# A change to a kernel

A Trainium2 kernel in raw Bass. Each change is traced through the code before it is run; then its result is given, and at the end why.

## The inputs

From the reference program:

~~~python
D_MODEL = 2048
BATCH = 1
SEQ = 256
DEPTH = 2
N_MIXERS = 2
HEAD_DIM = 128
FOX_HEADS = D_MODEL // HEAD_DIM
DIFF_HEADS = D_MODEL // (2 * HEAD_DIM)
D_FF = 256 * ((8 * D_MODEL // 3 + 255) // 256)
CONV_WIDTH = 3
NUM_BUCKETS = 32
MAX_DISTANCE = 128
Q_BLOCK = 128
NORM_EPS = 1e-6
SUBLN_EPS = 1e-5
N_FOX = (DEPTH + 1) // 2
N_DIFF = DEPTH // 2
kernel_name = "hybrid_fox_diffattn_convffn"
_drawn_inputs = setup_inputs
def setup_inputs(seed: int = 0) -> dict:
    key = jax.random.key(seed)
    ks = jax.random.split(key, 20)
    n = jax.random.normal
    D, F = D_MODEL, D_FF
    return {
        "x": n(ks[0], (BATCH, SEQ, D), jnp.float32),
        "attn_norm": 1.0 + 0.02 * n(ks[1], (DEPTH, D), jnp.float32),
        "ffn_norm": 1.0 + 0.02 * n(ks[2], (DEPTH, D), jnp.float32),
        "final_norm": 1.0 + 0.02 * n(ks[3], (D,), jnp.float32),
        "fox_w_in": n(ks[4], (N_FOX, D, 4 * D + FOX_HEADS), jnp.float32) * D ** -0.5,
        "fox_b_f": jax.random.uniform(ks[5], (N_FOX, FOX_HEADS), jnp.float32, 1.0, 4.0),
        "fox_qk_norm": 1.0 + 0.02 * n(ks[6], (N_FOX, 2, HEAD_DIM), jnp.float32),
        "fox_w_out": n(ks[7], (N_FOX, D, D), jnp.float32) * D ** -0.5,
        "diff_w_in": n(ks[8], (N_DIFF, D, 3 * D), jnp.float32) * D ** -0.5,
        "diff_lambda": 0.1 * n(ks[9], (N_DIFF, 4, HEAD_DIM), jnp.float32),
        "diff_subln": 1.0 + 0.02 * n(ks[10], (N_DIFF, 2 * HEAD_DIM), jnp.float32),
        "diff_w_out": n(ks[11], (N_DIFF, D, D), jnp.float32) * D ** -0.5,
        "rel_bias": 0.5 * n(ks[12], (NUM_BUCKETS, DIFF_HEADS, 2), jnp.float32),
        "ffn_w_in": n(ks[13], (DEPTH, D, 2 * F), jnp.float32) * D ** -0.5,
        "ffn_conv_w": n(ks[14], (DEPTH, CONV_WIDTH, F), jnp.float32) * CONV_WIDTH ** -0.5,
        "ffn_conv_b": 0.02 * n(ks[15], (DEPTH, F), jnp.float32),
        "ffn_w_out": n(ks[16], (DEPTH, F, D), jnp.float32) * F ** -0.5,
    }
def setup_inputs(seed=0):
    import zlib
    import numpy as np
    out = dict(_drawn_inputs(seed))
    spreads = {}
    factors = {'attn_norm': 2.865,
     'final_norm': 2.94,
     'fox_qk_norm': 8.0,
     'diff_subln': 5.34,
     'ffn_conv_b': 3.455}
    for name, (base, spread) in spreads.items():
        noise = np.random.default_rng([zlib.crc32(name.encode()), seed]).standard_normal(out[name].shape)
        drawn = base * np.exp(spread * noise) if base else spread * noise
        out[name] = __import__('jax').numpy.asarray(drawn.astype(out[name].dtype))
    for name, factor in factors.items():
        out[name] = (out[name] * factor).astype(out[name].dtype)
    return out
~~~

## The kernel

This version passes the check below. Parts that the changes do not touch are left out, as marked.

~~~python
import math
from contextlib import ExitStack
import numpy as np
import concourse.bass as bass
import concourse.mybir as mybir
F32 = mybir.dt.float32
F32R = mybir.dt.float32r
ALU = mybir.AluOpType
ACT = mybir.ActivationFunctionType
AX = mybir.AxisListType
P = 128
SEQ = 256
TT = SEQ // P
D = 2048
DC = D // P
HEADS = D // P
F = 256 * ((8 * D // 3 + 255) // 256)
FC = F // P
# ... lines 19 to 21 left out
BLOCK = 256
UK = 4
RING = 4
PAIRS = D // BLOCK
D_SIZES = [UK] * (DC // UK)
OUT_UNITS = 12
F_SIZES = [UK] * (FC - 3 * OUT_UNITS) + [UK - 1] * (UK * OUT_UNITS - FC)
UD = len(D_SIZES)
assert sum(F_SIZES) == FC and len(F_SIZES) == OUT_UNITS and UD == RING and OUT_UNITS % RING == 0
SCORES = SEQ + P
# ... lines 32 to 34 left out
SCALE = P ** -0.5
LAMBDA_INIT = 0.8 - 0.6 * math.exp(-0.3 * 1)
LINE = SEQ + P
FFN_BLOCKS = F // BLOCK
FOX_UNITS, DIFF_UNITS, GU_UNITS = 4 * UD, 3 * UD, 2 * UD
U_FOX = 0
U_FOX_OUT = U_FOX + PAIRS * FOX_UNITS
U_GU = [U_FOX_OUT + PAIRS * UD]
U_DOWN = [U_GU[0] + FFN_BLOCKS * GU_UNITS]
U_DIFF = U_DOWN[0] + PAIRS * OUT_UNITS
U_DIFF_OUT = U_DIFF + PAIRS * DIFF_UNITS
U_GU.append(U_DIFF_OUT + PAIRS * UD)
U_DOWN.append(U_GU[1] + FFN_BLOCKS * GU_UNITS)
UNITS = U_DOWN[1] + PAIRS * OUT_UNITS
# ... lines 49 to 54 stand in the diff
FIRST_SPLITS = [1, 3, 4, 5]
VTILES = 1 + 2 * DEPTH
def v_conv(layer, tap):
    return VROWS * (1 + 2 * layer) + FC * tap
# ... lines 59 to 71 left out
def trunk(nc, x, attn_norm, ffn_norm, final_norm, fox_w_in, fox_b_f, fox_qk_norm, fox_w_out, diff_w_in, diff_lambda,
# ... lines 73 to 76 left out
    def sb(name, shape, dtype=F32, at=None):
        size = 4 * int(np.prod(shape[1:]))
        if at is None:
            at = top[0]
            top[0] += (size + 31) // 32 * 32
# ... lines 82 to 93 stand in the diff
    rstd = sb("rstd", [P, SEQ])
    rstd_col = sb("rstd_col", [P, TT])
# ... lines 96 to 99 left out
    mean_sq = sb("mean_sq", [P, 2, SEQ])
    small = sb("small", [P, 32])
# ... lines 102 to 109 stand in the diff
    q_raw = sb("q_raw", [P, 2, SEQ])
    k_raw = sb("k_raw", [P, 2, SEQ])
# ... lines 112 to 114 left out
    gate = sb("gate", [P, 2, SEQ])
# ... lines 116 to 124 left out
    values = sb("values", [P, TT, BLOCK])
    mask = sb("mask", [P, SCORES])
    c_col = sb("c_col", [P, TT, HEADS])
# ... lines 128 to 131 left out
    f_raw = sb("f_raw", [P, DC, HEADS])
    f_work = sb("f_work", [HEADS, 4, SEQ])
    table = sb("table", [BUCKETS + 1, LINE])
    rel = sb("rel", [BUCKETS + 1, HEADS])
# ... lines 136 to 143 stand in the diff
    region_top = max(attention_top, top[0])
    assert region_top <= nc.sbuf_usable_end, (region_top, nc.sbuf_usable_end)
    final_g = sb("final_g", [P, 2, SEQ], at=tokens_at + 4 * DC * SEQ)
    def pb(name, shape):
        return ctx.enter_context(nc.psum_tensor(name, shape, F32))
    acc = [pb("acc_even", [P, 2, 512]), pb("acc_odd", [P, 2, 512])]
# ... lines 150 to 153 left out
    def sem(name):
        return ctx.enter_context(nc.semaphore(name))
    landed = [sem(f"landed{s}") for s in range(RING)]
# ... lines 157 to 162 stand in the diff
    misc_landed = sem("misc_landed")
# ... lines 164 to 198 left out
    line_ready = sem("line_ready")
    line_stored = sem("line_stored")
# ... lines 201 to 229 left out
    g_ready = sem("g_ready")
# ... lines 231 to 234 left out
    up_ready = sem("up_ready")
    product = sem("product")
    hidden_hi_ready = sem("hidden_hi_ready")
    hidden_ready = sem("hidden_ready")
# ... lines 239 to 269 left out
        for layer in range(DEPTH):
# ... lines 271 to 282 left out
    def _(pool):
# ... lines 284 to 289 left out
        pool.memset(heads_hi[:, :, 0:P].bitcast(F32), 0.0).then_inc(f_zero, 1)
        pool.memset(heads_lo[:, :, 0:P].bitcast(F32), 0.0).then_inc(f_zero, 1)
# ... lines 292 to 302 left out
        pool.dma_start(line_dram.ap(), lines[:, :]).then_inc(line_stored, 16)
        pool.wait_ge(line_stored, 16)
# ... lines 305 to 308 left out
    @block.tensor
# ... lines 310 to 325 stand in the diff
            pe.wait_ge(lo_ready, RING + const + 1 + i * stride)
# ... lines 327 to 336 stand in the diff
            for m in range(2):
                mm = pe.matmul(sum_ps[:, 0:SEQ], ones[:, :], square_sum[:, m, :], start=(m == 0), stop=(m == 1))
            mm.then_inc(sums_ready, 1)
        def norm_column(stage):
            pe.wait_ge(rstd_ready, stage + 1)
            for t in range(TT):
                mm = pe.matmul(out_ps[:, t:t + 1], rstd[0:1, t * P:(t + 1) * P], ones[0:1, 0:1], start=True, stop=True)
            mm.then_inc(col_ready, 1)
        pe.wait_ge(x_landed, 16)
        def turn_x(b):
            if b >= 2:
                pe.wait_ge(x_updated, b - 1)
            for m in range(2):
                for t in range(TT):
                    mm = pe.transpose(score_ps[:, b % 2, m * SEQ + t * P:m * SEQ + (t + 1) * P],
                                      x_rows[:, t, (2 * b + m) * P:(2 * b + m + 1) * P], identity[:, :])
            mm.then_inc(x_t, 1)
# ... lines 354 to 371 left out
        def turn_probs(p, n, heads):
# ... lines 373 to 376 left out
            mm.then_inc(probs_turned, 1)
        def attend(p, n, heads):
            pe.wait_ge(probs_t_ready, p + 1 + n)
            for j in range(2):
# ... lines 381 to 383 left out
                mm = pe.matmul(out_ps[:, j * SEQ + P:(j + 1) * SEQ], values[:, 1, j * P:(j + 1) * P],
                               probs_t[:, src, SEQ:SCORES], start=False, stop=True)
            mm.then_inc(attended_ps, 1)
        def fox_pair(i, first):
            u = U_FOX
            if not first:
                fox_scores(i - 1)
            for j in range(UD):
                if first:
                    if j < UD - 1:
                        turn_x(2 * j + 2)
                        turn_x(2 * j + 3)
# ... lines 396 to 402 stand in the diff
                    pe.wait_ge(misc_landed, 48)
# ... lines 404 to 409 left out
                pe.wait_ge(line_ready, 1)
# ... lines 411 to 417 stand in the diff
                    if first:
                        pe.wait_ge(f_lo, 1)
                        pe.wait_ge(rstd_col_ready, 1)
                        for k in range(DC):
                            o = out_ps[:, 0:SEQ]
                            pe.matmul(o, heads_hi[:, k, 0:P], in_hi[:, k, :], start=(k == 0), stop=False)
                            pe.matmul(o, heads_hi[:, k, 0:P], in_lo[:, k, :], start=False, stop=False)
                            mm = pe.matmul(o, heads_lo[:, k, 0:P], in_hi[:, k, :], start=False, stop=(k == DC - 1))
                        mm.then_inc(f_mult, 1)
# ... lines 427 to 435 left out
                    attend(i - 1, 0, 2)
# ... lines 437 to 443 stand in the diff
                    pe.matmul(sum_ps[:, :], ones[:, :], squares[:, :, :].rearrange("p m t -> p (m t)"),
                              start=True, stop=True).then_inc(k_sums, 1)
            for j in range(UD):
                if j == 0:
                    pe.wait_ge(drained, B_FOX + 4 * i + 2)
                unit_tokens(u + 12 + j, i, FOX_UNITS, UK * j, UK, DC - 1, 1)
                if j == 0 and first:
                    pe.wait_ge(f_step, 5)
                    for t in range(TT):
                        mm = pe.transpose(out_ps[:, t * HEADS:(t + 1) * HEADS], f_work[:, 3, t * P:(t + 1) * P],
                                          identity[0:HEADS, 0:HEADS])
                    mm.then_inc(f_t, 1)
# ... lines 456 to 458 left out
        def attention_out(u, blocks_drained, in0, stage, turned, last_pair):
            def two_blocks(i, first):
                for b in range(2):
                    for j in range(UD):
                        if j == 0 and first:
                            pe.wait_ge(drained, blocks_drained)
                        elif j == 0:
                            pe.wait_ge(x_updated, PAIRS * stage + 2 * i + b - 1)
                        if first and b == 0:
# ... lines 468 to 470 left out
                                turn_probs(PAIRS - 1, in0, turned)
# ... lines 472 to 478 stand in the diff
        def fox_last():
# ... lines 480 to 482 left out
        def feed_forward(layer):
            stage = 1 + 2 * layer
            def hidden_block(i, first):
                for g in range(2):
                    for j in range(UD):
                        if j == 0 and first:
                            pe.wait_ge(x_updated, PAIRS * stage + PAIRS - 1 + g)
                        elif j == 0:
# ... lines 491 to 497 stand in the diff
            with pe.Fori(1, FFN_BLOCKS) as i:
                hidden_block(i, False)
            def two_blocks(i, last):
                for b in range(2):
                    k = 0
                    for j, nk in enumerate(F_SIZES):
                        if j == 0 and isinstance(i, int):
                            pe.wait_ge((g_ready, up_ready)[b], FFN_BLOCKS * (layer + 1))
                        elif j == 0:
# ... lines 507 to 514 stand in the diff
                                final_turn(2 * i)
                            elif not isinstance(i, int):
# ... lines 517 to 520 left out
        def final_turn(n):
            pe.wait_ge(final_scaled, n + 1)
            for t in range(TT):
                for m in range(2):
                    mm = pe.transpose(out_ps[:, t * BLOCK + m * P:t * BLOCK + (m + 1) * P],
                                      final_g[:, m, t * P:(t + 1) * P], identity[:, :])
            mm.then_inc(final_t, 1)
        feed_forward(0)
        def diff_scores(p):
            pe.wait_ge(drained, B_DIFF + 3 * p + 2)
            for j in range(2):
                for q, keys, o in ((1, SEQ, 0), (0, P, SEQ)):
                    mm = pe.matmul(score_ps[:, j, o:o + keys], q_raw[:, j, q * P:(q + 1) * P], k_raw[:, j, 0:keys],
                                   start=True, stop=True)
            mm.then_inc(scores_done, 1)
        def subln_sums(p):
            pe.wait_ge(sub_squared, p + 1)
            for m in range(2):
                mm = pe.matmul(sum_ps[:, 0:SEQ], ones[:, :], squares[:, m, :], start=(m == 0), stop=(m == 1))
            mm.then_inc(sub_sums, 1)
        def diff_head(i, first):
            u = U_DIFF
            if not first:
                diff_scores(i - 1)
            for j in range(UD):
                if j == 0 and first:
                    pe.wait_ge(x_updated, PAIRS * 2 + PAIRS - 1)
                elif j == 0:
# ... lines 549 to 555 stand in the diff
                if j == 0 and first:
# ... lines 557 to 563 stand in the diff
                    turn_probs(i - 1, PAIRS, 1)
                if j == 2 and not first:
                    attend(i - 1, PAIRS, 1)
            for j in range(UD):
                if j == 0:
                    pe.wait_ge(drained, B_DIFF + 3 * i + 1)
                unit_tokens(u + 8 + j, i, DIFF_UNITS, UK * j, UK, DC - 1, 0)
# ... lines 571 to 586 left out
    def _(act):
# ... lines 588 to 597 left out
        for layer in range(DEPTH):
            taps = ffn_conv_w[layer].rearrange("w (c p) -> (w c) p", p=P)
            act.dma_start(vector_rows[0:2 * FC, 1 + 2 * layer, :], taps[0:2 * FC, :]).then_inc(rows_landed, 16)
            act.dma_start(vector_rows[0:FC, 2 + 2 * layer, :], taps[2 * FC:3 * FC, :]).then_inc(rows_landed, 16)
# ... lines 602 to 609 left out
        def split(const, i, stride, nk):
            s = const % RING
# ... lines 612 to 617 stand in the diff
            act.activation(log, mean, ACT.Ln).then_inc(sems["log"], 1)
            act.wait_ge(sems["log"], count)
# ... lines 620 to 622 left out
        def norm(stage):
            guess_rstd(token_norm, stage + 1, 1)
        def residual_pair(stage, b, g_column):
            act.wait_ge(x_updated, PAIRS * stage + 1 + b)
            act.wait_ge(sum_updated, (PAIRS + 1) * stage + 1 + b)
            act.activation(squares[:, :, :], residual[:, bass.ds(2 * b, 2), :], ACT.Square).then_inc(squared, 1)
            for m in range(2):
                ins = act.activation(in_hi[:, bass.ds(2 * b + m, 1), :], residual[:, bass.ds(2 * b + m, 1), :],
                                     ACT.Copy, scale=vectors[:, bass.ds(2 * b + (g_column + m), 1)])
            ins.then_inc(in_hi_ready, 1)
# ... lines 633 to 639 left out
        act.activation(small[:, 2:4], acc[1][:, 1, 0:2], ACT.Exp).then_inc(lam_exp, 1)
        act.wait_ge(misc_landed, 48)
        act.wait_ge(f_zero, 2)
        act.activation(heads_hi[:, :, 0:HEADS], f_raw[:, :, :], ACT.Copy).then_inc(f_hi, 1)
        def exponents(p, n):
            act.wait_ge(max_done, p + 1 + n)
            for j in range(2):
                act.activation(expd[:, j, 0:SEQ], logits[:, j, 0:SEQ], ACT.Exp, bias=neg_max[:, j:j + 1],
                               accum_out=exp_sum[:, j:j + 1])
                ins = act.activation(expd[:, j, SEQ:SCORES], logits[:, j, SEQ:SCORES], ACT.Exp,
                                     bias=neg_max[:, 2 + j:3 + j], accum_out=exp_sum[:, 2 + j:3 + j])
            ins.then_inc(exp_done, 1)
        def copy_probs(p, n, heads):
            act.wait_ge(probs_turned, p + 1 + n)
            act.activation(probs_t[:, 0:heads, :], score_ps[:, 0:heads, 0:SCORES], ACT.Copy).then_inc(probs_t_ready, 1)
        def heads_part(p, n):
            act.wait_ge(attended_done, p + 1 + n)
            act.activation(heads_hi[:, bass.ds(2 * p, 2), :], attended[:, :, :], ACT.Copy).then_inc(heads_hi_ready, 1)
# ... lines 658 to 663 stand in the diff
                    exponents(i - 1, 0)
                if j == 4:
                    act.wait_ge(drained, B_FOX + 1 + 4 * i)
                    act.activation(squares[:, :, :], q_raw[:, :, :], ACT.Square).then_inc(q_squared, 1)
# ... lines 668 to 673 left out
                if j == 8:
                    act.wait_ge(drained, B_FOX + 2 + 4 * i)
                    act.activation(squares[:, :, :], k_raw[:, :, :], ACT.Square).then_inc(k_squared, 1)
# ... lines 677 to 714 left out
        def feed_forward(layer):
            stage = 1 + 2 * layer
            n0 = FFN_BLOCKS * layer
# ... lines 718 to 723 stand in the diff
                    if j == 4:
                        act.wait_ge(g_ready, n0 + 1 + i)
                        for m in range(2):
                            ins = act.activation(conv[:, m, :], g_pad[:, m, 0:SEQ], ACT.Copy,
                                                 scale=vectors[:, bass.ds(2 * i + (v_conv(layer, 0) + m), 1)])
                        ins.then_inc(tap0, 1)
                    if j == 6:
                        act.wait_ge(tap2, n0 + 1 + i)
                        for m in range(2):
                            ins = act.activation(conv[:, m, :], conv[:, m, :], ACT.Gelu,
                                                 bias=vectors[:, bass.ds(2 * i + (v_conv(layer, 3) + m), 1)])
# ... lines 735 to 740 stand in the diff
            act.preload_act_table_set("natural_log_exp_and_others")
            def two_blocks(i, last):
                for b in range(2):
                    for j in range(OUT_UNITS):
                        if not (last and b == 1 and j >= OUT_UNITS - RING):
                            split(U_DOWN[layer] + RING + b * OUT_UNITS + j, i, 2 * OUT_UNITS,
                                  F_SIZES[(j + RING) % OUT_UNITS])
                    if layer < DEPTH - 1:
                        residual_pair(stage + 1, 2 * i + b, V_ATTN + DC * (layer + 1))
# ... lines 750 to 758 left out
        def final_pair(n):
# ... lines 760 to 763 left out
            for m in range(2):
                ins = act.activation(final_g[:, m, :], residual[:, bass.ds(2 * n + m, 1), :].rearrange("p a t -> p (a t)"),
                                     ACT.Copy, scale=vectors[:, bass.ds(2 * n + (V_FINAL + m), 1)])
            ins.then_inc(final_scaled, 1)
# ... lines 768 to 772 left out
            guess_rstd(sub_norm_sems, p + 1, 1)
# ... lines 774 to 779 stand in the diff
                    if j == 0:
# ... lines 781 to 811 left out
    def _(dve):
# ... lines 813 to 819 left out
        def two_wide(row):
            return row[:, None, :].to_broadcast((P, 2, SEQ))
        def residual_pair(stage, b, g_column, update):
            update(b).then_inc(x_updated, 1)
            finish_pair(stage, b, g_column)
        def finish_pair(stage, b, g_column):
            n = PAIRS * stage
            dve.wait_ge(squared, n + 1 + b)
            dve.wait_ge(sum_updated, (PAIRS + 1) * stage + 1 + b)
            dve.tensor_tensor(square_sum[:, :, :], square_sum[:, :, :], squares[:, :, :], ALU.add)\
               .then_inc(sum_updated, 1)
            if g_column is None:
# ... lines 832 to 834 left out
            for m in range(2):
                chunk = bass.ds(2 * b + m, 1)
                ins = dve.scalar_tensor_tensor(in_lo[:, chunk, :], residual[:, chunk, :],
# ... lines 838 to 847 stand in the diff
            dve.tensor_scalar(mean_sq[:, 0:wide, :], sums, 1.0 / n, epsilon, ALU.mult, ALU.add)\
               .then_inc(sems["mean"], 1)
        def finish_rstd(sems, count, dst, wide, done):
            sq, mean, first = (t[:, 0:wide, :] for t in (logs, mean_sq, guess))
            dve.wait_ge(sems["guess_sq"], count)
            dve.scalar_tensor_tensor(mean, sq, -0.5, mean, ALU.mult, ALU.mult).then_inc(sems["half"], 1)
            dve.wait_ge(sems["half"], count)
            dve.scalar_tensor_tensor(dst, mean, 1.5, first, ALU.add, ALU.mult).then_inc(done, 1)
            dve.wait_ge(done, count)
        def norm(stage):
            dve.wait_ge(sums_ready, stage + 1)
            dve.memset(square_sum[:, :, :], 0.0).then_inc(sum_updated, 1)
            take_mean(token_norm, 1, D, NORM_EPS)
            finish_rstd(token_norm, stage + 1, rstd[:, None, :], 1, rstd_ready)
# ... lines 862 to 873 stand in the diff
            dve.wait_ge(x_t, b + 1)
# ... lines 875 to 879 left out
        dve.tensor_copy(vectors[:, :], acc[1][:, 0, 0:VTILES * VROWS]).then_inc(vectors_ready, 1)
        dve.wait_ge(vectors_ready, 1)
        lam = vectors[:, V_LAM:V_LAM + 4].rearrange("p (a b) -> p a b", b=2)
        dve.tensor_tensor(small[:, 0:2], lam[:, :, 0], lam[:, :, 1], ALU.mult).then_inc(lam_prod, 1)
        dve.tensor_scalar(scaled[:, 0:1], vectors[:, V_QK:V_QK + 1], SCALE, None, ALU.mult).then_inc(scaled_ready, 1)
# ... lines 885 to 920 left out
        def fox_probs(p):
            inverse(p, 0)
            for j in range(2):
                for t, lo, hi in ((1, 0, SEQ), (0, SEQ, SCORES)):
                    s = j + 2 * (1 - t)
                    ins = dve.tensor_scalar(probs[:, j, lo:hi], expd[:, j, lo:hi], inv_sum[:, s:s + 1], None, ALU.mult)
            ins.then_inc(probs_done, 1)
        def fox_attended(p):
            dve.wait_ge(attended_ps, p + 1)
            dve.wait_ge(gate_ready, p + 1)
            dve.tensor_tensor(attended[:, :, :], out_ps[:, :].rearrange("p (m t) -> p m t", m=2), gate_sig[:, :, :],
                              ALU.mult).then_inc(attended_done, 1)
        def heads_part(p, n):
            dve.wait_ge(heads_hi_ready, p + 1 + n)
            dve.tensor_tensor(heads_lo[:, bass.ds(2 * p, 2), :], attended[:, :, :],
                              heads_hi[:, bass.ds(2 * p, 2), :].bitcast(F32), ALU.subtract).then_inc(heads_ready, 1)
        def fox_pair(i, first):
            if not first:
                fox_logits(i - 1)
            for j in range(FOX_UNITS):
                split(U_FOX + RING + j, i, FOX_UNITS, UK)
                if j == 2 and not first:
                    fox_probs(i - 1)
# ... lines 944 to 950 stand in the diff
                    dve.wait_ge(q_sums, i + 1)
                    take_mean(q_norm_sems, 2, P, NORM_EPS)
                if j == 10:
# ... lines 954 to 960 stand in the diff
                        dve.tensor_tensor(f_work[:, 3, :], out_ps[0:HEADS, 0:SEQ], rstd[0:HEADS, :], ALU.mult)\
                           .then_inc(f_step, 1)
                        dve.wait_ge(f_step, 1)
                        dve.tensor_scalar(f_work[:, 0, :], f_work[:, 3, :], small[0:HEADS, 8:9], None, ALU.add)\
# ... lines 965 to 968 left out
                    dve.scalar_tensor_tensor(q_norm[:, :, :], q_raw[:, :, :], scaled[:, 0:1], head_rstd[:, :, :],
                                             ALU.mult, ALU.mult).then_inc(q_ready, 1)
                if j == 9 and not first:
                    heads_part(i - 1, 0)
                if j == 10 and first:
# ... lines 974 to 979 left out
                    dve.wait_ge(f_step, 4)
# ... lines 981 to 987 stand in the diff
                if j == 12 and first:
                    dve.wait_ge(f_step, 5)
                    dve.scalar_tensor_tensor(
                        neg_c[:, :, :], f_work[:, 3, :][:, None, :].to_broadcast((HEADS, HEADS, SEQ)), -1.0,
                        identity[0:HEADS, 0:HEADS][:, :, None].to_broadcast((HEADS, HEADS, SEQ)),
                        ALU.mult, ALU.mult).then_inc(c_ready, 1)
                if j == 13:
                    if first:
                        dve.wait_ge(f_t, 1)
                        dve.tensor_copy(c_col[:, :, :], out_ps[:, 0:TT * HEADS].rearrange("p (t h) -> p t h", t=TT))\
                           .then_inc(c_ready, 1)
                    dve.wait_ge(gate_exped, i + 1)
                    dve.tensor_scalar(gate_exp[:, :, :], gate_exp[:, :, :], 1.0, None, ALU.add).then_inc(gate_step, 1)
# ... lines 1001 to 1007 stand in the diff
        def attention_out(u, stage, g_column, first_extra):
            def two_blocks(i, first):
                if first:
                    first_extra(None)
                for b in range(2):
                    for j in range(UD):
                        split(u + RING + b * UD + j, i, 2 * UD, UK)
# ... lines 1015 to 1021 stand in the diff
        def fox_last(j):
            if j is None:
# ... lines 1024 to 1030 left out
        def feed_forward(layer):
            stage = 1 + 2 * layer
            n0 = FFN_BLOCKS * layer
            dve.wait_ge(line_stored, 16)
            dve.memset(g_pad[:, :, 0:2], 0.0).then_inc(pad_zero, 1)
            def hidden_block(i, first):
                for j in range(GU_UNITS):
                    split(U_GU[layer] + RING + j, i, GU_UNITS, UK)
# ... lines 1039 to 1045 stand in the diff
                            for m in range(2):
                                ins = dve.scalar_tensor_tensor(
                                    conv[:, m, :], g_pad[:, m, tap:tap + SEQ],
                                    vectors[:, bass.ds(2 * i + (v_conv(layer, tap) + m), 1)], conv[:, m, :],
                                    ALU.mult, ALU.add)
                            ins.then_inc(done, 1)
# ... lines 1052 to 1058 stand in the diff
                dve.wait_ge(hidden_hi_ready, n0 + 1 + i)
                dve.tensor_tensor(hidden_lo[:, bass.ds(2 * i, 2), :], up[:, :, :],
                                  hidden_hi[:, bass.ds(2 * i, 2), :].bitcast(F32), ALU.subtract)\
                   .then_inc(hidden_ready, 1)
            hidden_block(0, True)
            with dve.Fori(1, FFN_BLOCKS) as i:
                hidden_block(i, False)
            def two_blocks(i, last):
                for b in range(2):
                    for j in range(OUT_UNITS):
                        if not (last and b == 1 and j >= OUT_UNITS - RING):
                            split(U_DOWN[layer] + RING + b * OUT_UNITS + j, i, 2 * OUT_UNITS,
                                  F_SIZES[(j + RING) % OUT_UNITS])
                        if layer == DEPTH - 1 and j == 4:
                            if b == 1:
                                final_copy(2 * i)
                            elif not (isinstance(i, int) and i == 0):
# ... lines 1076 to 1082 stand in the diff
                    two_blocks(i, False)
            else:
# ... lines 1085 to 1087 left out
        def final_copy(n):
            dve.wait_ge(final_t, n + 1)
            dve.tensor_copy(token_major[:, :, bass.ds(n * BLOCK, BLOCK)],
                            out_ps[:, :].rearrange("p (t c) -> p t c", t=TT)).then_inc(final_copied, 1)
        feed_forward(0)
        def diff_logits(p):
            dve.wait_ge(scores_done, PAIRS + 1 + p)
            dve.wait_ge(bias_landed, 16 + 16 * p)
            for j in range(2):
                for lo, hi in ((0, SEQ), (SEQ, SCORES)):
                    ins = dve.scalar_tensor_tensor(logits[:, j, lo:hi], score_ps[:, j, lo:hi], SCALE,
                                                   bias_tile[:, j, hi - lo - 1::-1], ALU.mult, ALU.add)
            ins.then_inc(logits_done, 1)
            maxima(p, PAIRS)
        def diff_probs(p):
# ... lines 1103 to 1113 left out
            ins.then_inc(probs_done, 1)
# ... lines 1115 to 1120 left out
        def diff_subln(p):
            finish_rstd(sub_norm_sems, p + 1, head_rstd[:, 0:1, :], 1, sub_rstd)
            for m in range(2):
                ins = dve.scalar_tensor_tensor(attended[:, m, :], attended[:, m, :], scaled[:, 1 + m:2 + m],
                                               head_rstd[:, 0, :], ALU.mult, ALU.mult)
            ins.then_inc(attended_done, 1)
        def diff_head(i, first):
            if not first:
                diff_logits(i - 1)
# ... lines 1130 to 1136 stand in the diff
                        diff_probs(i - 1)
                    if j == 7:
                        diff_copy(i - 1)
                    if j == 10:
                        diff_mean(i - 1)
# ... lines 1142 to 1152 stand in the diff
        diff_head(0, True)
        with dve.Fori(1, PAIRS) as i:
# ... lines 1155 to 1177 left out
def kernel(**inputs):
# ... lines 1179 to 1182 left out
    for name in _INS + ["buckets"]:
        a = bucket_table() if name == "buckets" else np.ascontiguousarray(inputs[name])
        arrays[f"in_{name}_dram"] = a
        args.append(nc.dram_tensor(f"in_{name}_dram", a.shape, mybir.dt.from_np(a.dtype), kind="ExternalInput").ap())
    args.append(nc.dram_tensor("out_0_dram", (1, SEQ, D), F32, kind="ExternalOutput").ap())
# ... lines 1188 to 1190 left out
~~~

## The check

Each version is built for the chip and then run in the instruction-level simulator with its race detector on. The run must end, and the outputs must be finite and agree with the reference within bounds. A version can fail by a data race, a semaphore race, a deadlock, NaN or inf, wrong values, a read of memory that it has not written, or a refusal by the build. The simulator fills memory that was never written with NaN and refuses most reads of bytes that still belong to an earlier tile. The race detector takes semaphore waits and drains, with what follows from them, as order. Queue order serves between TensorE's matmuls and transposes, except in the row-tile case below; on another engine it does not order a compute instruction's write after an earlier compute instruction's read, whatever the distance. It also counts as data races, when nothing orders them, two engines on one PSUM bank and 32-partition quadrant, reads included; two matmuls from different row tiles of one tiling mode into one bank and quadrant; and two Pool instructions in which different Q7 cores both read or both write the same 16 partitions, the cores being counted from each operand's start partition. A wait on an engine's compute instruction covers its earlier compute instructions. Most reads of SBUF or PSUM bytes last written under another tensor's name are refused, padding included.

## Change 1, to the kernel above

~~~diff
--- before.py
+++ after.py
@@ -49,6 +49,10 @@
 B_FOX = 0
 B_DIFF = B_FOX + 4 * PAIRS
 B_ALL = B_DIFF + 3 * PAIRS
+X_FOX = 0
+X_GU = [X_FOX + 3 * PAIRS]
+X_DIFF = X_GU[0] + 2 * FFN_BLOCKS
+X_GU.append(X_DIFF + 2 * PAIRS)
 V_ATTN, V_FFN, V_FINAL, V_QK, V_SUBLN, V_LAM = 0, 2 * DC, 4 * DC, 5 * DC, 5 * DC + 2, 5 * DC + 4
 VROWS = V_LAM + 4
 assert 2 * FC == VROWS
@@ -82,12 +86,12 @@
         return nc.alloc_sbuf_tensor_at(name, shape, dtype, offset=at)
     residual = sb("residual", [P, DC, SEQ])
     tokens_at = top[0]
-    in_hi = sb("in_hi", [P, DC, SEQ], F32R)
-    in_lo = sb("in_lo", [P, DC, SEQ], F32R)
+    in_hl = sb("in_hl", [P, DC, 2, SEQ], F32R)
     token_major = sb("token_major", [P, TT, D], at=tokens_at)
     raw = sb("raw", [P, RING, UK, BLOCK])
-    w_hi = sb("w_hi", [P, RING, UK, BLOCK], F32R)
-    w_lo = sb("w_lo", [P, RING, UK, BLOCK], F32R)
+    w_hl = sb("w_hl", [P, RING, UK, 2, BLOCK], F32R)
+    in_hi, in_lo = in_hl[:, :, 0, :], in_hl[:, :, 1, :]
+    w_hi, w_lo = w_hl[:, :, :, 0, :], w_hl[:, :, :, 1, :]
     vectors = sb("vectors", [P, VTILES * VROWS])
     identity = sb("identity", [P, P])
     ones = sb("ones", [P, P])
@@ -102,8 +106,8 @@
     scaled = sb("scaled", [P, 4])
     bias_tile = sb("bias_tile", [P, 2, SEQ])
     region = top[0]
-    heads_hi = sb("heads_hi", [P, DC, SEQ], F32R)
-    heads_lo = sb("heads_lo", [P, DC, SEQ], F32R)
+    heads_hl = sb("heads_hl", [P, DC, 2, SEQ], F32R)
+    heads_hi, heads_lo = heads_hl[:, :, 0, :], heads_hl[:, :, 1, :]
     rows16_at = top[0]
     x_rows = sb("x_rows", [P, TT, D])
     neg_c = sb("neg_c", [HEADS, HEADS, SEQ], at=rows16_at)
@@ -136,8 +140,8 @@
     lines = sb("lines", [HEADS, LINE])
     attention_top = top[0]
     top[0] = region
-    hidden_hi = sb("hidden_hi", [P, FC, SEQ], F32R)
-    hidden_lo = sb("hidden_lo", [P, FC, SEQ], F32R)
+    hidden_hl = sb("hidden_hl", [P, FC, 2, SEQ], F32R)
+    hidden_hi, hidden_lo = hidden_hl[:, :, 0, :], hidden_hl[:, :, 1, :]
     g_pad = sb("g_pad", [P, 2, SEQ + 2])
     conv = sb("conv", [P, 2, SEQ])
     up = sb("up", [P, 2, SEQ])
@@ -157,6 +161,10 @@
     hi_ready = sem("hi_ready")
     lo_ready = sem("lo_ready")
     multiplied = sem("multiplied")
+    cross_ready = sem("cross_ready")
+    summed = sem("summed")
+    half_added = sem("half_added")
+    values_half = sem("values_half")
     drained = sem("drained")
     rows_landed = sem("rows_landed")
     x_landed = sem("x_landed")
@@ -310,16 +318,16 @@
     def _(pe):
         pe.sem_inc(multiplied, RING)
         pe.wait_ge(const_ready, 3)
-        def unit_features(const, i, stride, k0, nk, last_k, x_hi, x_lo, bank):
+        def unit_features(const, i, stride, k0, nk, last_k, x_hl, bank):
             s = const % RING
             pe.wait_ge(lo_ready, RING + const + 1 + i * stride)
             for m in range(2):
                 for kk in range(nk):
                     k, c = k0 + kk, slice(m * P, (m + 1) * P)
-                    o = acc[bank][:, m, 0:SEQ]
-                    pe.matmul(o, w_hi[:, s, kk, c], x_hi[:, k, :], start=(k == 0), stop=False)
-                    pe.matmul(o, w_hi[:, s, kk, c], x_lo[:, k, :], start=False, stop=False)
-                    mm = pe.matmul(o, w_lo[:, s, kk, c], x_hi[:, k, :], start=False, stop=(k == last_k))
+                    pe.matmul(acc[bank][:, m, :], w_hi[:, s, kk, c], x_hl[:, k, :, :].rearrange("p a t -> p (a t)"),
+                              start=(k == 0), stop=False, skip_group_check=True)
+                    mm = pe.matmul(acc[bank][:, m, SEQ:2 * SEQ], w_lo[:, s, kk, c], x_hl[:, k, 0, :],
+                                   start=False, stop=(k == last_k), skip_group_check=True)
             mm.then_inc(multiplied, 1)
         def unit_tokens(const, i, stride, k0, nk, last_k, bank):
             s = const % RING
@@ -327,10 +335,10 @@
             for t in range(TT):
                 for kk in range(nk):
                     k, c = k0 + kk, slice(t * P, (t + 1) * P)
-                    o = acc[bank][:, t, 0:BLOCK]
-                    pe.matmul(o, in_hi[:, k, c], w_hi[:, s, kk, :], start=(k == 0), stop=False)
-                    pe.matmul(o, in_hi[:, k, c], w_lo[:, s, kk, :], start=False, stop=False)
-                    mm = pe.matmul(o, in_lo[:, k, c], w_hi[:, s, kk, :], start=False, stop=(k == last_k))
+                    pe.matmul(acc[bank][:, t, :], in_hi[:, k, c], w_hl[:, s, kk, :, :].rearrange("p a n -> p (a n)"),
+                              start=(k == 0), stop=False, skip_group_check=True)
+                    mm = pe.matmul(acc[bank][:, t, BLOCK:2 * BLOCK], in_lo[:, k, c], w_hi[:, s, kk, :],
+                                   start=False, stop=(k == last_k), skip_group_check=True)
             mm.then_inc(multiplied, 1)
         def norm_sums(stage):
             pe.wait_ge(sum_updated, (PAIRS + 1) * (stage + 1))
@@ -396,7 +404,7 @@
                     pe.wait_ge(in_ready, 2 * j + 2)
                 elif j == 0:
                     pe.wait_ge(drained, B_FOX + 4 * i - 1)
-                unit_features(u + j, i, FOX_UNITS, UK * j, UK, DC - 1, in_hi, in_lo, 0)
+                unit_features(u + j, i, FOX_UNITS, UK * j, UK, DC - 1, in_hl, 0)
                 if first and j == 1:
                     pe.wait_ge(lam_prod, 1)
                     pe.matmul(acc[1][:, 1, 0:2], ones[:, :], small[:, 0:2], start=True, stop=True).then_inc(lam_sum, 1)
@@ -411,7 +419,7 @@
             for j in range(UD):
                 if j == 0 and not first:
                     pe.wait_ge(drained, B_FOX + 4 * i)
-                unit_features(u + 4 + j, i, FOX_UNITS, UK * j, UK, DC - 1, in_hi, in_lo, 1)
+                unit_features(u + 4 + j, i, FOX_UNITS, UK * j, UK, DC - 1, in_hl, 1)
                 if j == 0 and first:
                     norm_column(0)
                 if j == (1 if first else 0):
@@ -437,7 +445,7 @@
             for j in range(UD):
                 if j == 0:
                     pe.wait_ge(drained, B_FOX + 4 * i + 1)
-                unit_features(u + 8 + j, i, FOX_UNITS, UK * j, UK, DC - 1, in_hi, in_lo, 0)
+                unit_features(u + 8 + j, i, FOX_UNITS, UK * j, UK, DC - 1, in_hl, 0)
                 if j == 1:
                     pe.wait_ge(k_squared, i + 1)
                     pe.wait_ge(q_norm_sems["mean"], i + 1)
@@ -472,7 +480,7 @@
                             if j == UD - 1:
                                 last_pair()
                                 pe.wait_ge(heads_ready, in0 + PAIRS)
-                        unit_features(u + b * UD + j, i, 2 * UD, UK * j, UK, DC - 1, heads_hi, heads_lo, b)
+                        unit_features(u + b * UD + j, i, 2 * UD, UK * j, UK, DC - 1, heads_hl, b)
             two_blocks(0, True)
             with pe.Fori(1, PAIRS // 2) as i:
                 two_blocks(i, False)
@@ -491,7 +499,7 @@
                             pe.wait_ge((g_ready, up_ready)[g], FFN_BLOCKS * layer + i)
                         if first and g == 0:
                             pe.wait_ge(in_ready, PAIRS * stage + 2 * j + 2)
-                        unit_features(U_GU[layer] + g * UD + j, i, GU_UNITS, UK * j, UK, DC - 1, in_hi, in_lo, g)
+                        unit_features(U_GU[layer] + g * UD + j, i, GU_UNITS, UK * j, UK, DC - 1, in_hl, g)
                     if first and g == 0:
                         norm_sums(stage)
             hidden_block(0, True)
@@ -507,8 +515,8 @@
                             pe.wait_ge(x_updated, PAIRS * (stage + 1) + 2 * i + b - 1)
                         if b == 0 and isinstance(i, int):
                             pe.wait_ge(hidden_ready, FFN_BLOCKS * layer + (k + nk + 1) // 2)
-                        unit_features(U_DOWN[layer] + b * OUT_UNITS + j, i, 2 * OUT_UNITS, k, nk, FC - 1, hidden_hi,
-                                      hidden_lo, b)
+                        unit_features(U_DOWN[layer] + b * OUT_UNITS + j, i, 2 * OUT_UNITS, k, nk, FC - 1, hidden_hl,
+                                      b)
                         k += nk
                         if layer == DEPTH - 1 and j == 3:
                             if b == 1:
@@ -549,7 +557,7 @@
                     pe.wait_ge(drained, B_DIFF + 3 * i)
                 if first:
                     pe.wait_ge(in_ready, PAIRS * 2 + 2 * j + 2)
-                unit_features(u + j, i, DIFF_UNITS, UK * j, UK, DC - 1, in_hi, in_lo, 0)
+                unit_features(u + j, i, DIFF_UNITS, UK * j, UK, DC - 1, in_hl, 0)
             if first:
                 norm_sums(2)
             for j in range(UD):
@@ -557,7 +565,7 @@
                     pe.wait_ge(x_updated, PAIRS * 2 + PAIRS)
                 elif j == 0:
                     pe.wait_ge(drained, B_DIFF + 3 * i - 1)
-                unit_features(u + 4 + j, i, DIFF_UNITS, UK * j, UK, DC - 1, in_hi, in_lo, 1)
+                unit_features(u + 4 + j, i, DIFF_UNITS, UK * j, UK, DC - 1, in_hl, 1)
                 if j == 0 and first:
                     norm_column(2)
                 if j == 0 and not first:
@@ -612,6 +620,9 @@
             act.wait_ge(landed[s], 16 * (const // RING + 1) + i * (16 * stride // RING))
             act.wait_ge(multiplied, const + 1 + i * stride)
             act.activation(w_hi[:, s, 0:nk, :], raw[:, s, 0:nk, :], ACT.Copy).then_inc(hi_ready, 1)
+        def copy_cross(const, i, stride, units_done, dst, bank):
+            act.wait_ge(multiplied, units_done)
+            act.activation(dst, acc[bank][:, :, SEQ:2 * SEQ], ACT.Copy).then_inc(cross_ready, 1)
         def guess_rstd(sems, count, wide):
             log, first, mean = (t[:, 0:wide, :] for t in (logs, guess, mean_sq))
             act.wait_ge(sems["mean"], count)
@@ -658,6 +669,10 @@
         def fox_pair(i, first):
             for j in range(FOX_UNITS):
                 split(U_FOX + RING + j, i, FOX_UNITS, UK)
+                if j in (3, 7, 11):
+                    n = j // UD
+                    copy_cross(X_FOX + n, i, 3, RING + U_FOX + j + 1 + i * FOX_UNITS,
+                               (q_raw, k_raw, gate)[n][:, :, :], n % 2)
                 if first and j == 3:
                     norm(0)
                 if j == 0 and not first:
@@ -718,6 +733,14 @@
             def hidden_block(i, first):
                 for j in range(GU_UNITS):
                     split(U_GU[layer] + RING + j, i, GU_UNITS, UK)
+                    if j == 3:
+                        copy_cross(X_GU[layer], i, 2, RING + U_GU[layer] + UD + i * GU_UNITS,
+                                   g_pad[:, :, 2:2 + SEQ], 0)
+                    if j == 7:
+                        if not first:
+                            act.wait_ge(hidden_ready, n0 + i)
+                        copy_cross(X_GU[layer] + 1, i, 2, RING + U_GU[layer] + 2 * UD + i * GU_UNITS,
+                                   up[:, :, :], 1)
                     if first and j == 3:
                         norm(stage)
                         act.preload_act_table_set("gelu_and_others")
@@ -735,6 +758,7 @@
                         ins.then_inc(gelu_done, 1)
                 act.wait_ge(product, n0 + 1 + i)
                 act.activation(hidden_hi[:, bass.ds(2 * i, 2), :], up[:, :, :], ACT.Copy).then_inc(hidden_hi_ready, 1)
+            act.wait_ge(line_stored, 16)
             hidden_block(0, True)
             with act.Fori(1, FFN_BLOCKS) as i:
                 hidden_block(i, False)
@@ -774,6 +798,9 @@
         def diff_head(i, first):
             for j in range(DIFF_UNITS):
                 split(U_DIFF + RING + j, i, DIFF_UNITS, UK)
+                if j in (3, 7):
+                    n = j // UD
+                    copy_cross(X_DIFF + n, i, 2, RING + U_DIFF + j + 1 + i * DIFF_UNITS, (q_raw, k_raw)[n][:, :, :], n)
                 if first and j == 3:
                     norm(2)
                 if not first:
@@ -838,10 +865,12 @@
                                                vectors[:, bass.ds(2 * b + (g_column + m), 1)],
                                                in_hi[:, chunk, :].bitcast(F32), ALU.mult, ALU.subtract)
             ins.then_inc(in_ready, 1)
-        def add_block(bank):
+        def add_block(bank, stage):
             def update(b):
                 pair = residual[:, bass.ds(2 * b, 2), :]
-                return dve.tensor_tensor(pair, pair, acc[bank][:, :, 0:SEQ], ALU.add)
+                dve.tensor_tensor(pair, pair, acc[bank][:, :, 0:SEQ], ALU.add).then_inc(half_added, 1)
+                dve.wait_ge(half_added, PAIRS * (stage - 1) + 1 + b)
+                return dve.tensor_tensor(pair, pair, acc[bank][:, :, SEQ:2 * SEQ], ALU.add)
             return update
         def take_mean(sems, wide, n, epsilon):
             sums = sum_ps[:, 0:wide * SEQ].rearrange("p (m t) -> p m t", m=wide)
@@ -862,12 +891,20 @@
         def norm_column(n):
             dve.wait_ge(col_ready, n)
             dve.tensor_copy(rstd_col[:, :], out_ps[:, 0:TT]).then_inc(rstd_col_ready, 1)
-        def scale_block(dst, bank):
-            return dve.tensor_tensor(dst, acc[bank][:, :, 0:SEQ], two_wide(rstd), ALU.mult)
-        def drain_values(bank, column_count):
+        def scale_block(const, i, stride, dst, bank):
+            dve.wait_ge(cross_ready, const + 1 + i * stride)
+            dve.tensor_tensor(dst, acc[bank][:, :, 0:SEQ], dst, ALU.add).then_inc(summed, 1)
+            dve.wait_ge(summed, const + 1 + i * stride)
+            return dve.tensor_tensor(dst, dst, two_wide(rstd), ALU.mult)
+        def drain_values(p, n, bank, column_count):
             dve.wait_ge(rstd_col_ready, column_count)
             for t in range(TT):
                 ins = dve.tensor_scalar(values[:, t, :], acc[bank][:, t, 0:BLOCK], rstd_col[:, t:t + 1], None, ALU.mult)
+            ins.then_inc(values_half, 1)
+            dve.wait_ge(values_half, p + 1 + n)
+            for t in range(TT):
+                ins = dve.scalar_tensor_tensor(values[:, t, :], acc[bank][:, t, BLOCK:2 * BLOCK],
+                                               rstd_col[:, t:t + 1], values[:, t, :], ALU.mult, ALU.add)
             ins.then_inc(drained, 1)
         dve.memset(square_sum[:, :, :], 0.0).then_inc(sum_updated, 1)
         def take_x(b):
@@ -944,7 +981,7 @@
                 if j == 3:
                     if first:
                         norm(0)
-                    scale_block(q_raw[:, :, :], 0).then_inc(drained, 1)
+                    scale_block(X_FOX, i, 3, q_raw[:, :, :], 0).then_inc(drained, 1)
                 if j == 4 and first:
                     norm_column(1)
                 if j == 6:
@@ -954,7 +991,7 @@
                     dve.wait_ge(k_sums, i + 1)
                     take_mean(k_norm_sems, 2, P, NORM_EPS)
                 if j == 7:
-                    scale_block(k_raw[:, :, :], 1).then_inc(drained, 1)
+                    scale_block(X_FOX + 1, i, 3, k_raw[:, :, :], 1).then_inc(drained, 1)
                 if j == 8:
                     if first:
                         dve.wait_ge(f_mult, 1)
@@ -981,7 +1018,7 @@
                     dve.tensor_tensor_scan(f_work[:, 3, :], f_work[:, 0, :], f_work[:, 2, :], 0.0, ALU.mult, ALU.add)\
                        .then_inc(f_step, 1)
                 if j == 11:
-                    scale_block(gate[:, :, :], 0).then_inc(drained, 1)
+                    scale_block(X_FOX + 2, i, 3, gate[:, :, :], 0).then_inc(drained, 1)
                     finish_rstd(k_norm_sems, i + 1, head_rstd[:, :, :], 2, k_rstd)
                     dve.scalar_tensor_tensor(k_norm[:, :, :], k_raw[:, :, :], vectors[:, V_QK + 1:V_QK + 2],
                                              head_rstd[:, :, :], ALU.mult, ALU.mult).then_inc(k_ready, 1)
@@ -1001,7 +1038,7 @@
                     dve.wait_ge(gate_step, i + 1)
                     dve.reciprocal(gate_sig[:, :, :], gate_exp[:, :, :]).then_inc(gate_ready, 1)
                 if j == 15:
-                    drain_values(1, 1)
+                    drain_values(i, 0, 1, 1)
         fox_pair(0, True)
         with dve.Fori(1, PAIRS) as i:
             fox_pair(i, False)
@@ -1015,7 +1052,7 @@
                         if first and b == 0:
                             first_extra(j)
                     dve.wait_ge(multiplied, RING + u + (b + 1) * UD + i * (2 * UD))
-                    residual_pair(stage, 2 * i + b, g_column, add_block(b))
+                    residual_pair(stage, 2 * i + b, g_column, add_block(b, stage))
             two_blocks(0, True)
             with dve.Fori(1, PAIRS // 2) as i:
                 two_blocks(i, False)
@@ -1039,7 +1076,7 @@
                     if j == 3:
                         if first:
                             norm(stage)
-                        scale_block(g_pad[:, :, 2:2 + SEQ], 0).then_inc(g_ready, 1)
+                        scale_block(X_GU[layer], i, 2, g_pad[:, :, 2:2 + SEQ], 0).then_inc(g_ready, 1)
                     if j == 5:
                         dve.wait_ge(tap0, n0 + 1 + i)
                         for tap, done in ((1, tap1), (2, tap2)):
@@ -1052,7 +1089,7 @@
                             if tap == 1:
                                 dve.wait_ge(tap1, n0 + 1 + i)
                     if j == 7:
-                        scale_block(up[:, :, :], 1).then_inc(up_ready, 1)
+                        scale_block(X_GU[layer] + 1, i, 2, up[:, :, :], 1).then_inc(up_ready, 1)
                         dve.wait_ge(gelu_done, n0 + 1 + i)
                         dve.wait_ge(up_ready, n0 + 1 + i)
                         dve.tensor_tensor(up[:, :, :], up[:, :, :], conv[:, :, :], ALU.mult).then_inc(product, 1)
@@ -1076,7 +1113,7 @@
                                 final_copy(2 * i - 1)
                     dve.wait_ge(multiplied, RING + U_DOWN[layer] + (b + 1) * OUT_UNITS + i * (2 * OUT_UNITS))
                     g_column = V_ATTN + DC * (layer + 1) if layer < DEPTH - 1 else None
-                    residual_pair(stage + 1, 2 * i + b, g_column, add_block(b))
+                    residual_pair(stage + 1, 2 * i + b, g_column, add_block(b, stage + 1))
             two_blocks(0, False)
             if layer < DEPTH - 1:
                 with dve.Fori(1, PAIRS // 2) as i:
@@ -1130,7 +1167,7 @@
             for j in range(DIFF_UNITS):
                 if j == 11:
                     dve.wait_ge(multiplied, RING + U_DIFF + DIFF_UNITS + DIFF_UNITS * i)
-                    drain_values(0, 2)
+                    drain_values(i, PAIRS, 0, 2)
                 split(U_DIFF + RING + j, i, DIFF_UNITS, UK)
                 if not first:
                     if j == 1:
@@ -1142,11 +1179,11 @@
                 if j == 3:
                     if first:
                         norm(2)
-                    scale_block(q_raw[:, :, :], 0).then_inc(drained, 1)
+                    scale_block(X_DIFF, i, 2, q_raw[:, :, :], 0).then_inc(drained, 1)
                 if j == 4 and first:
                     norm_column(2)
                 if j == 7:
-                    scale_block(k_raw[:, :, :], 1).then_inc(drained, 1)
+                    scale_block(X_DIFF + 1, i, 2, k_raw[:, :, :], 1).then_inc(drained, 1)
                 if j == 11 and not first:
                     diff_subln(i - 1)
                     heads_part(i - 1, PAIRS)
~~~

### Trace

1. The hunks in order.
- Constants: X_FOX=0; X_GU[0]=24; X_DIFF=24+44=68; X_GU[1]=84 (PAIRS=8, FFN_BLOCKS=22).
- in_hi/in_lo, w_hi/w_lo, heads and hidden become slices of `*_hl` tensors.
- New semaphores: cross_ready, summed, half_added, values_half.
- unit_features and unit_tokens: one 512-column matmul plus one 256-column matmul per chunk, with skip_group_check.
- Call sites pass the hl tensor.
- ACT gains copy_cross in fox (j=3, 7, 11), hidden (j=3, 7) and diff (j=3, 7), plus waits on hidden_ready and line_stored.
- DVE: add_block and drain_values each gain a second read of acc, and scale_block gains a second pass over dst.

2. Layout. in_hl is 16·2·256·4 = 32768 bytes, the two old tensors together; w_hl, heads_hl (32768) and hidden_hl (90112) likewise keep their sums, all multiples of 32. There is no growth, so every later address stays. token_major takes the first 16384 bytes at tokens_at and final_g the next 2048. They now lie over mixed hi and lo chunks. Does anything still read in_hl then? final_pair and final_copy run in the last down-projection, whose units read only hidden_hl. No in_hi is written there (`if layer < DEPTH - 1`) and g_column is None. The aliasing is harmless.

3. Operands of the matmul. `x_hl[:, k, :, :].rearrange("p a t -> p (a t)")` has strides 256 and 1, so it merges to 512 contiguous columns, which is the moving limit. acc[bank][:, m, :] is 512 fp32 = 2 KiB, one bank. w_hl[:, s, kk] merges the same way. In a 3-chunk unit kk<3 reads only what split wrote.

4. Bits. At k=0 the wide matmul with start=True clears the bank of m and writes both halves: hi·hi in 0:256, w_hi·x_lo in 256:512. The second matmul, start=False, adds w_lo·x_hi onto 256:512, where bits are now set. At k=1..15 both add. m=0 and m=1 are separate banks, so one start does not clear the other. Tokens: in_hi·w_hi | in_hi·w_lo, then in_lo·w_hi added right. The three products match the old ones. stop is never set on columns 0:256; the PSUM page of the Trainium skill says last_mm has no effect, and skip_group_check=True is passed. The lambda matmul in acc[1][:, 1, 0:2] met a later start on that bank before as well, in the same bank and columns.

5. Counts of cross_ready. Fox pair 0: ACT makes 1, 2, 3; DVE waits X_FOX+1=1, 2, 3. Pair 4: 13, 14, 15 against 0+1+12=13 onwards. Pair 7 ends at 24. FFN 0 block 0: waits 25, 26; block 21: 67, 68. Diff pair 0: 69, 70; pair 7: 83, 84. FFN 1 starts at 85. summed is made once per scale_block and has the same numbers. values_half: fox 1..8, diff p+1+8 = 9..16. half_added: stage 1 gives 1..8, stage 2 9..16, stage 4 25..32; update receives 2*i+b, so `PAIRS * (stage - 1) + 1 + b` follows. All increments of each come from one engine.

6. Does the copy see finished sums? Unit c leaves multiplied at RING+c+1. Fox j=3, i=0: wait 4+0+3+1=8, unit 3 done. Pair 4, j=11: 4+12+64=80, unit 75 done. Hidden j=7: RING+U_GU+8+8i, unit 7 done. Diff j=7: RING+U_DIFF+8+12i. All are right. Banks: q 0, k 1, gate 0; g 0, up 1; diff q 0, k 1. These agree with the PE calls.

7. Bank conflict between ACT and DVE? ACT reads acc[bank] right halves; DVE reads left halves of the same bank only after `dve.wait_ge(cross_ready, ...)`. PE may reuse the bank after drained, g_ready or up_ready, which now sit on the multiply after summed, later than both PSUM reads. Fox gate (bank 0) waits drained 4i+1, q; values (bank 1) waits 4i+2, k; next q waits 4i-1; next k waits 4i. drain_values puts drained on its last instruction, after both passes. add_block puts x_updated on its second add. Every bank handover is covered.

8. ACT overwriting q_raw at pair i, j=3, against pair i-1's readers. DVE reads q_raw for q_norm between j=8 and j=9. The wait on unit 16i+3 implies lo_ready for const 16i+3, which DVE gives at pair i-1, j=15. A wait covers DVE's earlier instructions, so q_norm is done, and k_norm (j=11) too. ACT's own Square needs more than queue order: DVE waited `q_sums, i + 1` before j=15, and q_sums follows q_squared; the PE line for that is left out, while the k_squared line is printed. gate's reader on ACT comes back through `dve.wait_ge(gate_exped, i + 1)` at j=13. Diff: PE itself reads q_raw and k_raw in diff_scores(i-1), issued before the units of pair i; multiplied at 12i+4 covers it.

9. g_pad. ACT writes columns 2:258 at block i, j=3. Earlier readers: tap0 on ACT (j=4), taps 1 and 2 on DVE (j=5). Unit 8i+3 needs DVE's split at block i-1, j=7, after the taps, and DVE waited tap0. The memset of columns 0:2 is disjoint. Against attention buffers under the region, PE units of U_GU come after all attention work, and the DMA out of lines is met by `act.wait_ge(line_stored, 16)`.

10. up. ACT's copy at j=7 follows its own hidden_hi read and DVE's hidden_lo read of block i-1. Multiplied at 8i+8 needs only DVE's split j=3 of block i, which already lies after hidden_lo; `act.wait_ge(hidden_ready, n0 + i)` states it too: block 1 waits 1, block 21 of layer 1 waits 43. Could it deadlock? hidden_ready n0+i needs hidden_hi_ready n0+i, given by ACT at the end of block i-1. No cycle arises. On the first block no such read is pending in that layer, and layer 1 comes after PE consumed layer 0's hidden.

11. Circular waits elsewhere: ACT runs split j, then copy_cross whose multiplied count equals the one split j already waited for, so it never blocks anew. In fox pair 0 the copy precedes norm(0) on ACT, while DVE does norm(0) before scale_block; neither waits backwards.

12. Operand rules. `tensor_tensor(dst, acc..., dst)` and the scalar_tensor_tensor in drain_values have one PSUM input each, fp32, with both passes separated by summed or values_half. The second pass computes acc·rstd_col + values, the wanted sum. residual is rewritten twice, with half_added between. Diff pair 0 writes q_raw over old hidden_hl bytes, whose PE readers precede unit U_DIFF.

13. Views: heads_hi and w_hi are now access patterns that are sliced again and bitcast, and heads_hi is also indexed with bass.ds. Bitcast keeps 4 bytes. The split on DVE is in left-out lines; its patterns have two free dimensions, which is legal.

14. Weighing. No printed line gives a race, a wrong count or a bad product. The riskiest new access is ACT's write into g_pad and q_raw ahead of DVE, closed by copy_cross's multiplied wait through lo_ready; for the lines DMA, by line_stored. What remains is the treatment of skip_group_check and of re-sliced views. The forecast is that it passes.

Verdict before the run: it passes the check (chance of passing: 86 in 100).

### Result

The version passed the check.

## Why change 1 passed

A near version failed with a data race:

~~~text
RaceCondition: Single-core race (core 0)
WRITE(g_pad_97) without proper synchronization with prior op READ(lines_95) that updates line_stored to 16, but this WRITE only waited on line_stored >= 0. The prior op is SDMA packets on SWDGE queue 0 (qPoolDynamic) engines 0,1,2,3,4,5,6,7,8,9,10,11,12,13,14,15 (#0 on engine 0).
Prior Instruction I-843 :  PL DMACopy wait:S[line_ready]>=1 out=[dt.float32@line_dram_set:[[384, 16], [1, 384]]] in=[dt.float32@lines_95_set:[[384, 16], [1, 384]]] queue=qPoolDynamic mode=Copy oob_is_err=True cce_op=AluOpType.bypass single_packet=False ant_dge_precooked=False  update:S[line_stored]+=16
[cut]
~~~

From that version to this one:

~~~diff
--- before.py
+++ after.py
@@ -759,4 +759,5 @@
                 act.wait_ge(product, n0 + 1 + i)
                 act.activation(hidden_hi[:, bass.ds(2 * i, 2), :], up[:, :, :], ACT.Copy).then_inc(hidden_hi_ready, 1)
+            act.wait_ge(line_stored, 16)
             hidden_block(0, True)
             with act.Fori(1, FFN_BLOCKS) as i:
~~~

The easiest place to break is the first write of `g_pad`. `g_pad` lies in the bytes reused from `region`, where `lines` lay, and the DMA `pool.dma_start(line_dram.ap(), lines[:, :])` reads them. In the kernel before the change only DVE wrote `g_pad`, after `dve.wait_ge(line_stored, 16)`. Now `copy_cross(X_GU[layer], ...)` makes ACT write `g_pad[:, :, 2:2 + SEQ]` before DVE's `scale_block`.

DVE's wait does not reach ACT through the units. The copy in block 0 waits for units U_GU+0 to U_GU+3. DVE split these RING = 4 units ahead, in `attention_out`, before its wait on `line_stored`. Its first split after that wait is U_GU+4.

The near version lacks only `act.wait_ge(line_stored, 16)`. Its message names WRITE(g_pad) against READ(lines), with `line_stored >= 0` where 16 was needed, and the DMA `I-843`. The writing instruction is cut, but DVE's printed writes of `g_pad` all follow its own wait for 16, and the added line acts on ACT alone, so it is ACT's write. With the line added, the run passes.

The deciding rule is the check's: the race detector orders by semaphore waits and what follows from them. The Trainium skill agrees that only the full 16 means that a DMA is done. Whether the near version would harm a chip: not run.

The trace in hindsight. The forecast was right. Step 9 decided it: it set the `lines` DMA against ACT's `g_pad` write and closed it with `act.wait_ge(line_stored, 16)`, though it did not show why DVE's own wait gives ACT no cover. Recounted: cross_ready waits 67 and 68, then 83 and 84; half_added 25 to 32; unit 75 at multiplied 80; DVE's split of unit 8i+3 at j=7 of block i-1; hidden_ready 43. Step 8 rested partly on left-out lines (q_squared on PE, the reader of `gate`), and step 13 on the unprinted DVE split. The pass settles, for the build and simulator only, the doubts of step 14 about `skip_group_check` and the re-sliced views.

To carry over. When a change makes another engine the first writer of a buffer that reuses earlier bytes, check that this engine itself is ordered after every earlier reader, DMAs included. A wait on the old writer's engine counts only if a semaphore chain that starts after that wait reaches the new writer.
